# A change to a kernel

A Trainium2 kernel in raw Bass. Each change is traced through the code before it is run; then its result is given, and at the end why.

## The inputs

From the reference program:

~~~python
D_MODEL = 1024
BATCH = 1
SEQ = 512
DEPTH = 2
CHUNK = 64
Q_BLOCK = 128
CONV_K = 4
EPS = 1e-6
GLA_HEADS = 4
GLA_DK = 64
GLA_DV = 128
GLA_QK = GLA_HEADS * GLA_DK
GLA_WIDTH = GLA_HEADS * GLA_DV
GLA_GATE_RANK = 16
GLA_GATE_TEMP = 16.0
DIFF_HEADS = 4
DIFF_DH = 64
DIFF_DV = 2 * DIFF_DH
DIFF_QK = DIFF_HEADS * 2 * DIFF_DH
DIFF_WIDTH = DIFF_HEADS * DIFF_DV
MIX_WIDTH = GLA_WIDTH + DIFF_WIDTH
GLA_CONV_WIDTH = 2 * GLA_QK + GLA_WIDTH
SPLIT_SIZES = (GLA_QK, GLA_QK, GLA_WIDTH, GLA_GATE_RANK, GLA_WIDTH,
               DIFF_QK, DIFF_QK, DIFF_WIDTH, DIFF_WIDTH)
IN_WIDTH = 2 * GLA_QK + 2 * GLA_WIDTH + GLA_GATE_RANK + 2 * DIFF_QK + 2 * DIFF_WIDTH
DEPTH_2 = 1
CHUNK_2 = 128
A_WIDTH = D_MODEL
A_HEADS = 8
A_HEAD_DIM = A_WIDTH // A_HEADS
B_WIDTH = D_MODEL
B_GROUPS = 16
B_GROUP_DIM = B_WIDTH // B_GROUPS
CONV_WIDTH = 3
D_FF = ((8 * D_MODEL // 3 + 127) // 128) * 128
N_IN = 2 * A_WIDTH + 3 * B_WIDTH + 2 * D_MODEL
_drawn_inputs = setup_inputs
def setup_inputs(seed=0):
    out = dict(first_inputs(seed))
    for name, value in second_inputs(seed + 1).items():
        if name != "x":
            out[name + "_2"] = value
    return out
def setup_inputs(seed=0):
    import zlib
    import numpy as np
    out = dict(_drawn_inputs(seed))
    spreads = {}
    factors = {'norm_g': 7.128,
     'w_gk': 3.165,
     'b_gk': 8.0,
     'gla_norm_g': 8.0,
     'qn_g': 8.0,
     'kn_g': 8.0,
     'lam_q1': 5.909,
     'lam_k1': 4.574,
     'lam_q2': 4.798,
     'lam_k2': 6.183,
     'diff_norm_g': 8.0,
     'sgu_norm_2': 200.0,
     'sgu_b_2': 200.0,
     'ffn2_norm_2': 83.912,
     'ffn1_norm_2': 8.0,
     'ffn1_w_in_2': 2.867,
     'ffn1_w_out_2': 2.875,
     'mix_norm_2': 5.925}
    for name, (base, spread) in spreads.items():
        noise = np.random.default_rng([zlib.crc32(name.encode()), seed]).standard_normal(out[name].shape)
        drawn = base * np.exp(spread * noise) if base else spread * noise
        out[name] = __import__('jax').numpy.asarray(drawn.astype(out[name].dtype))
    for name, factor in factors.items():
        out[name] = (out[name] * factor).astype(out[name].dtype)
    return out
~~~

## The kernel

This version passes the check below. Parts that the changes do not touch are left out, as marked.

~~~python
import math
from contextlib import ExitStack
import numpy as np
import concourse.bass as bass
import concourse.mybir as mybir
F32 = mybir.dt.float32
F32R = mybir.dt.float32r
ALU = mybir.AluOpType
ACT = mybir.ActivationFunctionType
AX_X = mybir.AxisListType.X
P = 128
D = 1024
S = 512
KT = D // P
TB = S // P
EPS = 1e-6
LAYERS = 2
CHUNK = 64
NCH = S // CHUNK
HEADS = 4
DK = 64
RANK = 16
CONV_K = 4
GLA_QK = 256
# ... lines 25 to 28 left out
CW = 16 * P
# ... lines 30 to 40 left out
CHUNK0 = {"layer0": 0, "layer1": L_UNITS, "ffn1": 2 * L_UNITS}
CHUNK0["mixer"] = CHUNK0["ffn1"] + FFN_CHUNKS
CHUNK0["ffn2"] = CHUNK0["mixer"] + M_UNITS
STEPS = HEADS * TB
# ... lines 45 to 52 stand in the diff
             for j in range(n) for p in range(4)]
    after = {}
    def put(n, *stage):
        after.setdefault(n, []).append(stage)
# ... lines 57 to 102 left out
def build(nc, ins, out):
    ctx = ExitStack()
    with ctx:
        def sem(name):
            return ctx.enter_context(nc.semaphore(name))
# ... lines 108 to 115 left out
        def sb(name, shape, dt=F32):
# ... lines 117 to 120 left out
        ps = ctx.enter_context(nc.psum_tensor("ps", [P, 8, 512], F32))
        x = sb("x", [P, KT, S])
        xh = sb("xh", [P, KT, S], F32R)
        xl = sb("xl", [P, KT, S], F32R)
        raw = [sb(f"raw{u}", [P, CW]) for u in range(2)]
        wh = [sb(f"wh{u}", [P, CW], F32R) for u in range(2)]
        wl = [sb(f"wl{u}", [P, CW], F32R) for u in range(2)]
        ones = sb("ones", [P, P])
        ident = sb("ident", [P, P])
# ... lines 130 to 133 left out
        sumsq = sb("sumsq", [P, S])
        sq = sb("sq", [P, 2, S])
        tmp = sb("tmp", [P, 2, S])
# ... lines 137 to 139 left out
        mod = sb("mod", [P, LAYERS, 24])
        b_ada = sb("b_ada", [P, LAYERS, 24])
        norm_g = sb("norm_g", [P, LAYERS, KT])
        gains = sb("gains", [P, 4, KT])
        c_col = sb("c_col", [P, KT])
        c_act = sb("c_act", [P, KT])
        conv_w = sb("conv_w", [P, LAYERS, KT, CONV_K])
        conv2_w = sb("conv2_w", [P, KT, 3])
        sgu_g = sb("sgu_g", [P, KT])
        qk_g = sb("qk_g", [P, LAYERS, 2])
        qkg = sb("qkg", [P, LAYERS])
        lam_in = sb("lam_in", [P, LAYERS, 4, DK])
        lam_p = sb("lam_p", [P, LAYERS, 2, DK])
        lam_s = sb("lam_s", [P, LAYERS, 2])
        lam_e = sb("lam_e", [P, LAYERS, 2])
        neglam = sb("neglam", [P, LAYERS])
        o_g = sb("o_g", [P, LAYERS, 2, P])
        wgk = sb("wgk", [RANK + 1, LAYERS, GLA_QK])
        glr = sb("glr", [32, S])
        wr_raw = sb("wr_raw", [P, LAYERS, KT, RANK])
        arena = cursor[0]
        def place(name, shape, dt=F32):
            n = (4 * int(np.prod(shape[1:])) + 31) // 32 * 32
# ... lines 163 to 169 stand in the diff
        u_in = place("u_in", [P, KT, S + CONV_K - 1])
        at_conv = cursor[0]
        conv = place("conv", [P, KT, S])
        q = place("q", [P, HEADS, S])
        k_tok = place("k_tok", [P, TB, WIDTH])
        at_kf = cursor[0]
        kf = place("kf", [P, HEADS, S])
        at_v = cursor[0]
        v = place("v", [P, TB, WIDTH])
        at_zg = cursor[0]
        zg = place("zg", [P, TB, 2 * WIDTH])
        at_p = cursor[0]
        prob = place("prob", [P, 2, 2, S])
        attn_t = place("attn_t", [P, 2, S])
        at_od = cursor[0]
        o_diff = place("o_diff", [P, TB, WIDTH])
        ss_qk = place("ss_qk", [P, 2, TB, 8])
        r_qk = place("r_qk", [P, 2, TB, 8])
        nrq = place("nrq", [P, TB, 8])
        smax = place("smax", [P, 2, 2])
        nbias = place("nbias", [P, 2, 2])
        zs = place("zs", [P, 2, 2])
        rz = place("rz", [P, 2, 2])
        ss_o = place("ss_o", [P, 2, TB, HEADS])
        sd_o = place("sd_o", [P, 2, TB, HEADS])
        r_o = place("r_o", [P, 2, TB, HEADS])
        aend = place("aend", [P, 2, NCH])
# ... lines 197 to 204 left out
        o_gla = at("o_gla", [P, TB, WIDTH], F32, at_conv + 4 * S * 4)
        o = (o_gla, o_diff)
        acc_late = at("acc_late", [P, 4 * D], F32, at_zg)
        ada_late = [at(f"ada_late{n}", [P, D], F32, (at_od, at_od + 4 * D, at_v, at_v + 4 * D)[n])
                    for n in range(4)]
        cursor[0] = arena
        fh = place("fh", [P, FT, S], F32R)
        fl = place("fl", [P, FT, S], F32R)
        gate = place("gate", [P, 2, S])
        cursor[0] = arena
        at_v2 = cursor[0]
        v2 = place("v2", [P, TB, D])
        u2 = place("u2", [P, KT, S])
        bh = at("bh", [P, KT, S], F32R, at_v2)
        bl = at("bl", [P, KT, S], F32R, at_v2 + KT * S * 4)
        ah = place("ah", [P, KT, S], F32R)
        al = place("al", [P, KT, S], F32R)
        at_m = cursor[0]
        cv = place("cv", [P, KT, S])
        mh = at("mh", [P, KT, S], F32R, at_m)
        at_ml = cursor[0]
        ml = place("ml", [P, KT, S], F32R)
        ws_t = at("ws_t", [P, KT, P], F32, at_ml)
        bs = at("bs", [P, KT, P], F32, at_ml + 4096)
        v2_sq = at("v2_sq", [P, D], F32, at_ml + 8192)
        ss_v = at("ss_v", [P, 3, TB], F32, at_ml + 12288)
        gc = place("gc", [P, 2, S])
        tpad = place("tpad", [P, 2, S + 2])
        y = at("y", [P, KT, S], F32, arena)
        raw_landed = [sem(f"raw_landed{u}") for u in range(2)]
# ... lines 235 to 239 left out
        small_in = sem("small_in")
        x_in = sem("x_in")
        c_in = sem("c_in")
        mod_in = sem("mod_in")
        mod_ready = sem("mod_ready")
        xn_ready = sem("xn_ready")
# ... lines 246 to 258 stand in the diff
        lam_exp = sem("lam_exp")
        x_ready = sem("x_ready")
        sq_ready = sem("sq_ready")
# ... lines 262 to 332 left out
        for l in range(LAYERS):
            segments += [(ins[f"layer{l}_stream"], L_UNITS, CW)]
        segments += [(ins["ffn1_in_stream"], FT, CW), (ins["ffn1_out_stream"], 2 * KT, FW),
                     (ins["mixer_stream"], M_UNITS, CW),
                     (ins["ffn2_in_stream"], FT, CW), (ins["ffn2_out_stream"], 2 * KT, FW)]
        CHUNKS = sum(count for _, count, _ in segments)
        small = [
            (gains, ins["gains"]),
            (conv_w, ins["conv_w"]), (conv2_w, ins["conv2_w"]), (sgu_g, ins["sgu_g"]), (qk_g, ins["qk_g"]),
            (wr_raw, ins["w_lr"]),
        ]
        N_SMALL = 16 * (len(small) + 3 + LAYERS)
        @block.sync
        def _(sp):
            sp.dma_start(c_col[:], ins["c_col"]).then_inc(c_in, 16)
# ... lines 348 to 356 stand in the diff
                    sp.dma_start(raw[u][:, 0:size], dram[i * 2 + u]).then_inc(raw_landed[u], 16)
            chunk = 0
            for dram, count, size in segments:
                if chunk == 0:
                    with sp.Fori(0, count // 2 - 1) as i:
                        load_pair(dram[2:], size, i, 2)
                else:
                    with sp.Fori(0, count // 2) as i:
                        load_pair(dram, size, i, chunk)
                chunk += count
            for k in range(KT):
                sp.wait_ge(y_ready, k + 1)
                sp.dma_start(out[:, k], y[:, k]).then_inc(y_out, 16)
            sp.wait_ge(y_out, 16 * KT)
        @block.gpsimd
        def _(pool):
            nc.gpsimd.memset(ones[:], 1.0).then_inc(pool_step, 1)
# ... lines 374 to 380 stand in the diff
                                    pattern=[[-1, P]], channel_multiplier=1).then_inc(pool_step, 1)
            def split(size, i, chunk, u):
                pool.wait_ge(w_high, i * 2 + (chunk + u + 1))
                nc.gpsimd.tensor_tensor(wl[u][:, 0:size], raw[u][:, 0:size], wh[u][:, 0:size].bitcast(F32),
# ... lines 385 to 388 left out
                    for u in range(2):
                        split(size, i, chunk, u)
                chunk += count
# ... lines 392 to 408 stand in the diff
                ins_.then_inc(act_step, 1)
                act.wait_ge(act_step, chain[0])
            def take_high(chunk, i=0):
                if isinstance(i, int) and chunk >= CHUNKS:
                    return
                u = chunk % 2
                act.wait_ge(raw_landed[u], i * 16 + (16 * (chunk // 2) + 16))
# ... lines 416 to 421 stand in the diff
                la, k, col, _ = ADA_LATE_PIECES[n]
                if n >= 4:
                    act.wait_ge(late_used, n - 3)
                act.dma_start(ada_late[n % 4][:], ins["w_ada"][la, k, :, col:col + D]
# ... lines 426 to 436 left out
            def output_squares(n, unit, chunk, count):
                for j in range(count):
# ... lines 439 to 442 left out
                    if j < count - 1:
                        take_high(chunk + j + 2)
                        squares(n, (2 * j + 1,))
            def norm(n, splits=True):
                act.wait_ge(norm_ss, n + 1)
                nc.scalar.activation(norm_sd[:], ps[:, 6, 0:TB], ACT.Sqrt, bias=eps[:, 0:1],
                                     scale=1.0 / D).then_inc(norm_root, 1)
# ... lines 450 to 463 stand in the diff
                take_high(first + 1)
                if splits:
                    for k in range(KT):
                        high(f"norm{n}", k, xh[:, k])
            def high(name, k, dst):
                at_ = SPLIT0[name] + k
                act.wait_ge(tmp_ready, at_ + 1)
# ... lines 471 to 476 stand in the diff
                def empty(stage, j, t):
                    unit = unit0 + PART0[stage] + j
                    u = unit % 2
                    act.wait_ge(tile_done, 2 * unit + t + 1)
                    if t:
                        take_high(unit + 2)
                    bank = ps[:, 2 * u + t]
                    if stage == "conv":
                        dst = u_in[:, 2 * j + t, CONV_K - 1:]
                    elif stage == "q":
                        dst = q[:, 2 * j + t]
                    else:
                        dst = {"k": k_tok, "v": v, "z": zg}[stage][:, 2 * t:2 * t + 2, 256 * j:256 * j + 256]
                        bank = bank.rearrange("p (b c) -> p b c", b=2)
                    nc.scalar.activation(dst, bank, ACT.Copy).then_inc(banks_free[u], 1)
                def mix_highs(j):
                    g, tb = j // TB, j % TB
                    act.wait_ge(o_turned, l * 8 + j + 1)
                    nc.scalar.activation(xh[:, 4 * g:4 * g + 4, tb * P:tb * P + P],
                                         ps[:, 4 + j % 4].rearrange("p (h c) -> p h c", h=4),
                                         ACT.Copy).then_inc(mix_high, 1)
# ... lines 498 to 508 left out
                def copy_turned(s):
# ... lines 510 to 513 left out
                    nc.scalar.activation(attn_t[:, s % 2, 0:n], ps[:, 6, 0:n], ACT.Copy
                                         ).then_inc(at_copied, 1)
                def copy_o(s):
                    qb, h = s // HEADS, s % HEADS
                    act.wait_ge(pv_done, l * STEPS + s + 1)
                    nc.scalar.activation(o_diff[:, qb, h * P:h * P + P], ps[:, 7, 0:P],
                                         ACT.Copy).then_inc(o_copied, 1)
                for stage, *at_ in ORDER:
# ... lines 522 to 524 left out
                    elif stage == "lr":
                        act.wait_ge(glr_done, l + 1)
                        nc.scalar.activation(glr[0:RANK], ps[0:RANK, 4], ACT.Copy).then_inc(glr_copied, 1)
# ... lines 528 to 533 left out
                    elif stage == "conv_act":
                        for m in at_[0]:
                            act.wait_ge(conv_done, l * KT + m + 1)
                            nc.scalar.activation(conv[:, m], conv[:, m], ACT.Silu).then_inc(conv_act, 1)
# ... lines 538 to 550 left out
                    elif stage == "turn_v":
                        tb = at_[0]
                        act.wait_ge(gv_turned, l * TB + tb + 1)
                        nc.scalar.activation(gv[:, tb], ps[:, 4 + tb % 2], ACT.Copy).then_inc(gv_ready, 1)
                    elif stage == "read_out":
                        tb = at_[0]
                        act.wait_ge(gla_o, l * TB + tb + 1)
                        nc.scalar.activation(o_gla[:, tb].rearrange("p (a b c) -> p a b c", a=2, b=2),
                                             ps[:, 6:8, 0:256].rearrange("p b (a c) -> p a b c", a=2),
                                             ACT.Copy).then_inc(gla_copied, 1)
# ... lines 561 to 567 left out
                    elif stage == "turn_keys":
                        for h in range(HEADS):
                            act.wait_ge(k_turned, l * HEADS + h + 1)
                            nc.scalar.activation(kf[:, h], ps[:, 4 + h], ACT.Copy).then_inc(kf_ready, 1)
# ... lines 572 to 582 left out
                    elif stage == "z_act":
# ... lines 584 to 587 left out
                        nc.scalar.activation(part, part, ACT.Silu).then_inc(z_act, 1)
# ... lines 589 to 595 left out
            def ffn(name, n):
# ... lines 597 to 599 left out
                with act.Fori(0, FT // 2) as i:
                    for u in range(2):
                        act.wait_ge(tile_done, i * 4 + (2 * unit + 2 * u + 1))
                        act.wait_ge(tmp_ready, i * 2 + (split + u - 1))
                        nc.scalar.activation(gate[:, u], ps[:, 2 * u], ACT.Silu).then_inc(ff_gate, 1)
# ... lines 605 to 631 left out
            act.dma_start(ws_t[:], ins["sgu_w_t"]).then_inc(sgu_in, 16)
# ... lines 633 to 650 left out
            with act.Fori(0, M_CX // 2) as i:
                for u in range(2):
                    act.wait_ge(tile_done, i * 4 + (2 * unit + 2 * u + 1))
                    act.wait_ge(m_prod, i * 2 + (u + 1))
                    nc.scalar.activation(gc[:, u], ps[:, 2 * u], ACT.Copy).then_inc(m_gc, 1)
# ... lines 656 to 668 left out
            for j in range(KT):
# ... lines 670 to 677 left out
                act.sem_inc(banks_free[0], 2)
# ... lines 679 to 687 left out
        def _(pe):
# ... lines 689 to 697 left out
            def feature_unit(i, unit, chunk, u, moving):
                claim(i, unit, u)
                chunk_ready(i, chunk, u)
                for t in range(2):
                    mh_, ml_ = moving[t]
                    for k in range(KT):
                        cols = slice((t * KT + k) * P, (t * KT + k + 1) * P)
# ... lines 705 to 707 left out
            def token_block(u, tb):
                cols = slice(tb * P, tb * P + P)
                dst = ps[:, 2 * u + tb // 2, (tb % 2) * 256:(tb % 2) * 256 + 256]
# ... lines 711 to 724 left out
            def first_feature_unit(unit, chunk, moving, low0):
                claim(0, unit, 0)
                chunk_ready(0, chunk, 0)
                for k in range(KT):
                    pe.wait_ge(low_ready, low0 + k + 1)
                    for t in range(2):
                        cols = slice((t * KT + k) * P, (t * KT + k + 1) * P)
                        last = products(ps[:, t], (wh[0][:, cols], wl[0][:, cols]),
# ... lines 733 to 735 left out
            def first_token_unit(unit, chunk, low0):
                claim(0, unit, 0)
                chunk_ready(0, chunk, 0)
                for k in range(KT):
                    pe.wait_ge(low_ready, low0 + k + 1)
                    w = slice(k * 256, k * 256 + 256)
                    for tb in range(TB):
                        cols = slice(tb * P, tb * P + P)
                        dst = ps[:, tb // 2, (tb % 2) * 256:(tb % 2) * 256 + 256]
                        nc.tensor.matmul(dst, xh[:, k, cols], wh[0][:, w],
                                         start=(k == 0 and tb % 2 == 0), stop=False)
                        nc.tensor.matmul(dst, xl[:, k, cols], wh[0][:, w], start=False, stop=False)
                        last = nc.tensor.matmul(dst, xh[:, k, cols], wl[0][:, w], start=False,
# ... lines 749 to 752 left out
                with pe.Fori(0, count // 2) as i:
                    for u in range(2):
                        body(i, unit, chunk, u)
# ... lines 756 to 764 stand in the diff
                    nc.tensor.matmul(ps[:, 6, tb:tb + 1], sumsq[:, tb * P:tb * P + P], ones[:, 0:1],
                                     start=(tb == 0), stop=False)
                pe.wait_ge(sq_ready, (n + 1) * KT)
                for tb in range(TB):
                    last = nc.tensor.matmul(ps[:, 6, tb:tb + 1], sq[:, 1, tb * P:tb * P + P], ones[:, 0:1],
                                            start=False, stop=(tb == TB - 1))
                last.then_inc(norm_ss, 1)
            def norm_spread(n):
                pe.wait_ge(diag_ready, n + 1)
                nc.tensor.matmul(ps[:, 7], ones[:], sq[:, 1], start=True,
                                 stop=True).then_inc(norm_bc, 1)
            def norm(n):
                norm_sums(n)
                norm_spread(n)
            pe.wait_ge(consts, N_CONST)
# ... lines 780 to 801 stand in the diff
                    if (stage, j) == ("conv", 0):
                        if p == 0:
                            first_feature_unit(unit0, unit0, (xh, xl), SPLIT0[f"norm{l}"])
# ... lines 805 to 808 left out
                    if stage in ("conv", "q"):
                        for k in range(half * KT // 2, (half + 1) * KT // 2):
                            cols = slice((t * KT + k) * P, (t * KT + k + 1) * P)
                            last = products(ps[:, 2 * u + t], (wh[u][:, cols], wl[u][:, cols]),
# ... lines 813 to 815 left out
                    if half:
                        last.then_inc(tile_done, 1)
                out_unit = unit0 + L_UNITS - L_OUT
                def turn_output(j):
                    g, tb = j // TB, j % TB
                    pe.wait_ge(o_normed, l * 8 + j + 1)
                    for h in range(HEADS):
                        last = nc.tensor.transpose(ps[:, 4 + j % 4, h * P:h * P + P],
                                                   o[g][:, tb, h * P:h * P + P], ident[:])
                    last.then_inc(o_turned, 1)
                def first_out(ks):
                    for u in range(2):
                        for t in range(2):
                            for k in ks:
                                cols = slice((t * KT + k) * P, (t * KT + k + 1) * P)
                                last = products(ps[:, 2 * u + t], (wh[u][:, cols], wl[u][:, cols]),
                                                (xh[:, k], xl[:, k]), k == 0, k == KT - 1)
                            if ks[-1] == KT - 1:
# ... lines 834 to 884 left out
                for stage, *at_ in ORDER:
# ... lines 886 to 912 left out
                    elif stage == "turn_k":
                        pe.wait_ge(conv_act, l * KT + 4)
                        pe.wait_ge(decay_exp, 2 * l + 2)
                        for tb in range(TB):
                            for p in range(2):
                                c0 = (tb % 2) * 256 + p * P
                                last = nc.tensor.transpose(ps[:, 6 + tb // 2, c0:c0 + P],
                                                           conv[:, 2 + p, tb * P:tb * P + P], ident[:])
                        last.then_inc(gk_turned, 1)
                    elif stage == "turn_v":
# ... lines 923 to 927 left out
                        for h in range(HEADS):
                            last = nc.tensor.transpose(ps[:, 4 + tb % 2, h * P:h * P + P],
                                                       conv[:, 4 + h, tb * P:tb * P + P], ident[:])
# ... lines 931 to 938 left out
                    elif stage == "q_sums":
                        pe.wait_ge(q_sq, (l + 1) * HEADS)
                        pe.wait_ge(state_ready, (l + 1) * NCH)
                        for h in range(HEADS):
                            for tb in range(TB):
                                last = nc.tensor.matmul(ps[:, 5, tb * 8 + 2 * h:tb * 8 + 2 * h + 2],
# ... lines 945 to 951 stand in the diff
                                                        start=True, stop=True)
                        last.then_inc(q_ss, 1)
                    elif stage == "turn_keys":
                        pe.wait_ge(k_normed, l + 1)
                        pe.wait_ge(gla_copied, (l + 1) * TB)
                        for h in range(HEADS):
                            for tb in range(TB):
                                last = nc.tensor.transpose(ps[:, 4 + h, tb * P:tb * P + P],
                                                           k_tok[:, tb, h * P:h * P + P], ident[:])
# ... lines 961 to 990 left out
            def ffn(name, n):
# ... lines 992 to 1000 left out
                def output_tile(i, m, low0=None):
                    claim(i, unit, m)
                    for half in range(2):
                        pe.wait_ge(w_ready, i * 4 + (chunk + 2 * m + half + 1))
                        for kk in range(FH):
# ... lines 1006 to 1008 left out
                            cols = slice(kk * P, kk * P + P)
# ... lines 1010 to 1061 left out
        def _(dve):
            chain = [0]
            def link(ins_):
                chain[0] = chain[0] + 1
                ins_.then_inc(dve_step, 1)
                dve.wait_ge(dve_step, chain[0])
            def low(name, k, dst, hi):
                at_ = SPLIT0[name] + k
                dve.wait_ge(high_ready, at_ + 1)
                nc.vector.tensor_tensor(dst, tmp[:, k % 2], hi.bitcast(F32), ALU.subtract).then_inc(low_ready, 1)
# ... lines 1072 to 1075 left out
            def add_square(n, m):
# ... lines 1077 to 1084 left out
                if m == KT - 2:
                    dve.wait_ge(sq_used, at_ + 1)
                    dve.sem_inc(sumsq_ready, 1)
            def norm_head(n):
                dve.wait_ge(norm_root, n + 1)
                dve.sem_inc(sq_used, 1)
# ... lines 1091 to 1094 left out
            def norm(n, gain, shift=None):
# ... lines 1096 to 1098 left out
                for k in range(KT):
# ... lines 1100 to 1106 left out
                    if shift is None:
                        nc.vector.scalar_tensor_tensor(out=tmp[:, k % 2], in0=x[:, k],
                                                       scalar=gain[:, k:k + 1], in1=ps[:, 7],
                                                       op0=ALU.mult, op1=ALU.mult).then_inc(tmp_ready, 1)
                    else:
                        link(nc.vector.tensor_tensor(tmp[:, k % 2], x[:, k], ps[:, 7], ALU.mult))
                        nc.vector.tensor_scalar(tmp[:, k % 2], tmp[:, k % 2], gain[:, k:k + 1],
                                                shift[:, k:k + 1], ALU.mult, ALU.add).then_inc(tmp_ready, 1)
# ... lines 1115 to 1118 left out
            def residual(n, unit, scale_of, whole_unit):
                for m in range(KT):
# ... lines 1121 to 1125 left out
                    nc.vector.scalar_tensor_tensor(out=x[:, m], in0=ps[:, 2 * u + t], scalar=scale_of(m),
                                                   in1=x[:, m], op0=ALU.mult, op1=ALU.add
                                                   ).then_inc(x_ready, 1)
                    dve.wait_ge(x_ready, (n - 1) * KT + m + 1)
                    dve.sem_inc(banks_free[u], 2 if whole_unit else 1)
            for u in range(2):
                dve.sem_inc(banks_free[u], 2)
# ... lines 1133 to 1135 left out
            for h in range(2):
                rows = slice(h * 64, h * 64 + 64)
                nc.vector.memset(inchunk[rows, h:h + 1], 1.0 / 16).then_inc(consts, 1)
# ... lines 1139 to 1145 stand in the diff
                if before is None:
                    ins_ = nc.vector.tensor_scalar(dst, w, c_act[:, k:k + 1], None, ALU.mult)
                else:
                    dve.wait_ge(used, before)
# ... lines 1150 to 1168 stand in the diff
            def rank_zeros():
                link(nc.vector.memset(wr_h[:].bitcast(F32), 0.0))
                link(nc.vector.memset(wr_l[:].bitcast(F32), 0.0))
            def rank_weights(l):
                link(nc.vector.tensor_copy(wr_h[:, :, 0:RANK], wr_raw[:, l]))
                nc.vector.tensor_tensor(wr_l[:, :, 0:RANK], wr_raw[:, l], wr_h[:, :, 0:RANK].bitcast(F32),
# ... lines 1175 to 1177 left out
            def spread_x(ks):
                for k in ks:
                    nc.vector.tensor_tensor(xn[:, k], x[:, k], ps[:, 7], ALU.mult).then_inc(xn_ready, 1)
            def first_low(k):
                dve.wait_ge(high_ready, k + 1)
                nc.vector.tensor_tensor(xl[:, k], tmp[:, k % 2], xh[:, k].bitcast(F32), ALU.subtract
                                        ).then_inc(low_ready, 1)
# ... lines 1185 to 1200 stand in the diff
                if k >= 2:
                    dve.wait_ge(low_ready, k - 1)
                nc.vector.tensor_scalar(tmp[:, k % 2], xn[:, k], mod[:, 0, 8 + k:9 + k], mod[:, 0, k:k + 1],
                                        ALU.mult, ALU.add).then_inc(tmp_ready, 1)
# ... lines 1205 to 1210 left out
            dve.wait_ge(small_in, N_SMALL)
            nc.vector.tensor_tensor(qkg[:], qk_g[:, :, 0], qk_g[:, :, 1], ALU.mult).then_inc(dve_step, 1)
            nc.vector.tensor_tensor(lam_p[:], lam_in[:, :, 0:4:2], lam_in[:, :, 1:4:2], ALU.mult
# ... lines 1214 to 1218 left out
            link(nc.vector.tensor_scalar(qkg[:], qkg[:], DK ** -0.5, None, ALU.mult))
            nc.vector.tensor_reduce(lam_s[:], lam_p[:], AX_X, ALU.add).then_inc(lam_ready, 1)
            for l in range(LAYERS):
                link(nc.vector.tensor_scalar(o_g[:, l, 1], o_g[:, l, 1], 1.0 - lam_init(l), None, ALU.mult))
            for l in range(LAYERS):
                unit0 = UNIT0[f"layer{l}"]
                if l:
                    norm(l, mod[:, l, 8:16], mod[:, l, 0:8])
                if l == 0:
                    dve.wait_ge(lam_exp, 1)
                    for ll in range(LAYERS):
                        link(nc.vector.scalar_tensor_tensor(out=neglam[:, ll:ll + 1], in0=lam_e[:, ll, 1:2],
                                                            scalar=-lam_init(ll), in1=lam_e[:, ll, 0:1],
                                                            op0=ALU.add, op1=ALU.subtract))
# ... lines 1233 to 1262 left out
                def combine(s):
# ... lines 1264 to 1268 left out
                    nc.vector.scalar_tensor_tensor(out=prob[:, s % 2, 0, 0:n], in0=prob[:, s % 2, 0, 0:n],
                                                   scalar=rz[:, s % 2, 0:1], in1=prob[:, s % 2, 1, 0:n],
                                                   op0=ALU.mult, op1=ALU.add).then_inc(attn_ready, 1)
# ... lines 1272 to 1278 left out
                for stage, *at_ in ORDER:
                    if stage == "ada":
                        if l == 0:
# ... lines 1282 to 1286 left out
                            if n == ADA_LATE - 1:
                                dve.wait_ge(late_used, ADA_LATE)
                                dve.sem_inc(ada_sum, 1)
# ... lines 1290 to 1312 left out
                    elif stage == "outer":
# ... lines 1314 to 1317 left out
                        for p in range(2):
                            if c == 0:
                                ins_ = nc.vector.tensor_copy(states[:, 0, p], ps[:, 4, p * 256:p * 256 + 256])
                            else:
                                ins_ = nc.vector.scalar_tensor_tensor(
                                    out=states[:, c, p], in0=states[:, c - 1, p], scalar=aend[:, p, c:c + 1],
                                    in1=ps[:, 4 + c % 2, p * 256:p * 256 + 256], op0=ALU.mult, op1=ALU.add)
# ... lines 1325 to 1327 left out
                    elif stage == "gla_ss":
                        dve.wait_ge(gla_copied, l * TB + at_[0] + 1)
                        head_sums(0, at_[0])
                        if at_[0] == TB - 1:
                            dve.sem_inc(o_var, 1)
                    elif stage == "q_squares":
                        for h in range(HEADS):
                            copied("q", h // 2, h % 2)
                            nc.vector.tensor_tensor((sq, tmp)[h // 2][:, h % 2], q[:, h], q[:, h], ALU.mult
# ... lines 1337 to 1339 left out
                    elif stage == "k_sums":
# ... lines 1341 to 1343 left out
                        link(nc.vector.tensor_reduce(ss_qk[:, 0].rearrange("p b g -> p (b g)"),
                                                     k_sq[:].rearrange("p b (g d) -> p (b g) d", d=DK),
                                                     AX_X, ALU.add))
                    elif stage == "qk_norm":
                        dve.wait_ge(q_ss, l + 1)
# ... lines 1349 to 1356 stand in the diff
                        keys = k_tok[:].rearrange("p b (g d) -> p (b g) d", d=DK)
                        rk = r_qk[:, 0].rearrange("p b g -> p (b g)").unsqueeze(2)
                        nc.vector.tensor_tensor(keys, keys, rk.to_broadcast([P, TB * 8, DK]), ALU.mult
# ... lines 1360 to 1372 left out
                    elif stage == "gated":
                        g, tb = at_
                        if g == 1 and tb == 0:
                            dve.sem_inc(o_var, 1)
# ... lines 1377 to 1384 left out
                if l + 1 < LAYERS:
# ... lines 1386 to 1388 left out
                residual(l + 1, unit0 + L_UNITS - L_OUT, lambda m: mod[:, l, 16 + m:17 + m], False)
            def ffn(name, n, gain):
# ... lines 1391 to 1393 left out
                with dve.Fori(0, FT // 2) as i:
                    for u in range(2):
# ... lines 1396 to 1401 left out
                        dve.sem_inc(banks_free[u], 2)
# ... lines 1403 to 1413 left out
            dve.sem_inc(m_prod, 2)
# ... lines 1415 to 1419 left out
            dve.sem_inc(m_root_in, 1)
# ... lines 1421 to 1424 left out
            dve.sem_inc(m_vn, 1)
            unit += M_V + M_U
            for j in range(M_CX):
# ... lines 1428 to 1431 left out
                dve.sem_inc(banks_free[u], 2)
                dve.sem_inc(m_prod, 1)
# ... lines 1434 to 1440 left out
            for h in range(KT):
# ... lines 1442 to 1447 left out
                dve.sem_inc(sgu_free, 1)
                nc.vector.tensor_tensor(tmp[:, h % 2], tmp[:, h % 2], u2[:, h], ALU.mult).then_inc(tmp_ready, 1)
# ... lines 1450 to 1452 left out
            for m in range(KT):
# ... lines 1454 to 1459 left out
                dve.sem_inc(banks_free[u], 1)
                low("gb", m, bl[:, m], bh[:, m])
            unit += M_GB
            for j in range(KT):
# ... lines 1464 to 1468 left out
                dve.sem_inc(banks_free[1], 2)
                nc.vector.tensor_tensor(tmp[:, j % 2], gc[:, 0], gc[:, 1], ALU.add).then_inc(tmp_ready, 1)
                dve.wait_ge(tmp_ready, SPLIT0["merge"] + j + 1)
                dve.sem_inc(m_sig_used, 2)
# ... lines 1473 to 1496 left out
def kernel(x, c, w_ada, b_ada, norm_g, w_in, conv_w, w_gk, b_gk, gla_norm_g, qn_g, kn_g, lam_q1, lam_k1,
# ... lines 1498 to 1520 left out
    at, cols = 0, {}
    for name, n in (("gq", 256), ("gk", 256), ("gv", 512), ("lr", RANK), ("gz", 512), ("dq", 512),
                    ("dk", 512), ("dv", 512), ("dz", 512)):
        cols[name] = slice(at, at + n)
# ... lines 1525 to 1542 left out
    ins = {name: nc.dram_tensor(name, a.shape, F32, kind="ExternalInput").ap() for name, a in arrays.items()}
# ... lines 1544 to 1547 left out
~~~

## The check

Each version is built for the chip and then run in the instruction-level simulator with its race detector on. The run must end, and the outputs must be finite and agree with the reference within bounds. A version can fail by a data race, a semaphore race, a deadlock, NaN or inf, wrong values, a read of memory that it has not written, or a refusal by the build. The simulator fills memory that was never written with NaN and refuses most reads of bytes that still belong to an earlier tile. The race detector takes semaphore waits and drains, with what follows from them, as order. Queue order serves between TensorE's matmuls and transposes, except in the row-tile case below; on another engine it does not order a compute instruction's write after an earlier compute instruction's read, whatever the distance. It also counts as data races, when nothing orders them, two engines on one PSUM bank and 32-partition quadrant, reads included; two matmuls from different row tiles of one tiling mode into one bank and quadrant; and two Pool instructions in which different Q7 cores both read or both write the same 16 partitions, the cores being counted from each operand's start partition. A wait on an engine's compute instruction covers its earlier compute instructions. Most reads of SBUF or PSUM bytes last written under another tensor's name are refused, padding included.

## Change 1, to the kernel above

~~~diff
--- before.py
+++ after.py
@@ -45,8 +45,7 @@
 ADA_LATE_PIECES = [(0, k, 2 * D, 0) for k in range(KT)] + \
                   [(1, k, part * D, (1 + part) * D) for k in range(KT) for part in range(3)]
 ADA_LATE = len(ADA_LATE_PIECES)
-ADA_PE = (0, 1, 3, 5)
-ADA_DVE = (2, 4, 6, 7)
+ADA_COLS = 4
 def layer_order():
     parts = [("part", stage, j, p) for stage, n in
              (("conv", L_CONV), ("q", L_Q), ("k", L_K), ("v", L_V), ("z", L_Z))
@@ -163,7 +162,7 @@
             t = at(name, shape, dt, cursor[0])
             cursor[0] += n
             return t
-        acc = place("ada_acc", [P, 2 * D])
+        c_wide = place("c_wide", [P, KT, 32])
         ada_w = [place(f"ada_w{k}", [P, 2 * D]) for k in range(KT)]
         xn = place("xn", [P, KT, S])
         cursor[0] = arena
@@ -246,13 +245,14 @@
         ada_landed = [sem(f"ada_landed{k}") for k in range(KT)]
         late_landed = [sem(f"late_landed{n}") for n in range(4)]
         late_used = sem("late_used")
-        ada_used = sem("ada_used")
         consts = sem("consts")
         dve_step = sem("dve_step")
         act_step = sem("act_step")
         pool_step = sem("pool_step")
         c_ready = sem("c_ready")
         ada_sum = sem("ada_sum")
+        ada_rows = sem("ada_rows")
+        rows_copied = sem("rows_copied")
         ada_cols = sem("ada_cols")
         ada_read = sem("ada_read")
         lam_ready = sem("lam_ready")
@@ -348,9 +348,9 @@
             sp.dma_start(x[:], ins["x_t"]).then_inc(x_in, 16)
             for k in range(KT):
                 sp.dma_start(ada_w[k][:], ins["w_ada"][0, k, :, 0:2 * D]).then_inc(ada_landed[k], 16)
-                if k == 1:
-                    sp.dma_start(raw[0][:], ins["layer0_stream"][0]).then_inc(raw_landed[0], 16)
-            sp.dma_start(raw[1][:], ins["layer0_stream"][1]).then_inc(raw_landed[1], 16)
+                if k in (0, 5):
+                    u = k // 5
+                    sp.dma_start(raw[u][:], ins["layer0_stream"][u]).then_inc(raw_landed[u], 16)
             def load_pair(dram, size, i, chunk):
                 for u in range(2):
                     sp.wait_ge(w_ready, i * 2 + (chunk + u - 1))
@@ -374,7 +374,8 @@
             nc.gpsimd.memset(ident[:], 0.0).then_inc(pool_step, 1)
             nc.gpsimd.memset(later[:], 1.0 / 16).then_inc(pool_step, 1)
             nc.gpsimd.memset(glr[:], 1.0).then_inc(pool_step, 1)
-            pool.wait_ge(pool_step, 4)
+            nc.gpsimd.memset(c_wide[:], 0.0).then_inc(pool_step, 1)
+            pool.wait_ge(pool_step, 5)
             nc.gpsimd.affine_select(out=ident[:], in_=ident[:], compare_op=ALU.not_equal, fill=1.0, base=0,
                                     pattern=[[-1, P]], channel_multiplier=1).then_inc(pool_step, 1)
             nc.gpsimd.affine_select(out=later[:], in_=later[:], compare_op=ALU.is_gt, fill=0.0, base=0,
@@ -392,17 +393,18 @@
         N_CONST = 10
         @block.scalar
         def _(act):
-            act.dma_start(b_ada[:], ins["b_ada"]).then_inc(mod_in, 16)
-            act.dma_start(norm_g[:], ins["norm_g"]).then_inc(mod_in, 16)
-            for dst, src in small:
-                act.dma_start(dst[:], src).then_inc(small_in, 16)
-            act.dma_start(lam_in[:], ins["lam"].to_broadcast([P, LAYERS * 4 * DK])
-                          .rearrange("p (l a d) -> p l a d", l=LAYERS, a=4)).then_inc(small_in, 16)
-            act.dma_start(o_g[:], ins["o_g"].to_broadcast([P, LAYERS * 2 * P])
-                          .rearrange("p (l a d) -> p l a d", l=LAYERS, a=2)).then_inc(small_in, 16)
-            act.dma_start(wgk[0:RANK], ins["w_gk"]).then_inc(small_in, 16)
-            for l in range(LAYERS):
-                act.dma_start(wgk[RANK:RANK + 1, l], ins["b_gk"][l:l + 1]).then_inc(small_in, 16)
+            def small_loads():
+                act.dma_start(b_ada[:], ins["b_ada"]).then_inc(mod_in, 16)
+                act.dma_start(norm_g[:], ins["norm_g"]).then_inc(mod_in, 16)
+                for dst, src in small:
+                    act.dma_start(dst[:], src).then_inc(small_in, 16)
+                act.dma_start(lam_in[:], ins["lam"].to_broadcast([P, LAYERS * 4 * DK])
+                              .rearrange("p (l a d) -> p l a d", l=LAYERS, a=4)).then_inc(small_in, 16)
+                act.dma_start(o_g[:], ins["o_g"].to_broadcast([P, LAYERS * 2 * P])
+                              .rearrange("p (l a d) -> p l a d", l=LAYERS, a=2)).then_inc(small_in, 16)
+                act.dma_start(wgk[0:RANK], ins["w_gk"]).then_inc(small_in, 16)
+                for l in range(LAYERS):
+                    act.dma_start(wgk[RANK:RANK + 1, l], ins["b_gk"][l:l + 1]).then_inc(small_in, 16)
             chain = [0]
             def link(ins_):
                 chain[0] += 1
@@ -416,6 +418,8 @@
                 nc.scalar.activation(wh[u][:], raw[u][:], ACT.Copy).then_inc(w_high, 1)
             act.wait_ge(c_in, 16)
             nc.scalar.activation(c_act[:], c_col[:], ACT.Silu).then_inc(c_ready, 1)
+            act.wait_ge(pool_step, 5)
+            nc.scalar.activation(c_wide[:, :, 0], c_col[:], ACT.Silu).then_inc(c_ready, 1)
             def late_load(n):
                 if n >= ADA_LATE:
                     return
@@ -450,14 +454,14 @@
                 first = (0, CHUNK0["layer1"], CHUNK0["ffn1"], CHUNK0["mixer"], CHUNK0["ffn2"], CHUNKS)[n]
                 if n == 0:
                     take_high(first)
+                    take_high(first + 1)
+                    act.wait_ge(ada_rows, 1)
+                    nc.scalar.activation(tmp[:, 0], ps[:, 4], ACT.Copy).then_inc(rows_copied, 1)
+                    act.wait_ge(mod_ready, 1)
                     for k in range(KT):
                         act.wait_ge(xn_ready, k + 1)
-                        if k == 0:
-                            act.wait_ge(mod_ready, 1)
                         nc.scalar.activation(xh[:, k], xn[:, k], ACT.Identity, bias=mod[:, 0, k:k + 1],
                                              scale=mod[:, 0, 8 + k:9 + k]).then_inc(high_ready, 1)
-                        if k == 1:
-                            take_high(first + 1)
                     act.wait_ge(lam_ready, 1)
                     nc.scalar.activation(lam_e[:], lam_s[:], ACT.Exp).then_inc(lam_exp, 1)
                     return
@@ -471,6 +475,7 @@
                 nc.scalar.activation(dst, tmp[:, k % 2], ACT.Copy).then_inc(high_ready, 1)
             act.wait_ge(consts, N_CONST)
             squares(0)
+            small_loads()
             for l in range(LAYERS):
                 unit0 = UNIT0[f"layer{l}"]
                 norm(l)
@@ -756,9 +761,11 @@
             both_x = [(xh, xl), (xh, xl)]
             def ada_tile(k):
                 pe.wait_ge(ada_landed[k], 16)
-                for m in range(16):
-                    nc.tensor.matmul(ps[:, 4, m:m + 1], ada_w[k][:, m * P:m * P + P], c_act[:, k:k + 1],
-                                     start=(k == ADA_PE[0] and m == 0), stop=False)
+                for b in range(ADA_COLS):
+                    last = nc.tensor.matmul(ps[32 * b:32 * b + 32, 4], c_wide[:, k], ada_w[k][:, b * S:b * S + S],
+                                            start=(k == 0), stop=(k == KT - 1))
+                if k == KT - 1:
+                    last.then_inc(ada_rows, 1)
             def norm_sums(n):
                 pe.wait_ge(sumsq_ready, n + 1)
                 for tb in range(TB):
@@ -780,22 +787,19 @@
             for l in range(LAYERS):
                 unit0 = UNIT0[f"layer{l}"]
                 if l == 0:
-                    pe.wait_ge(c_ready, 1)
-                    ada_tile(ADA_PE[0])
-                    ada_tile(ADA_PE[1])
+                    pe.wait_ge(c_ready, 2)
+                    ada_tile(0)
                     norm_sums(0)
-                    ada_tile(ADA_PE[2])
+                    ada_tile(1)
                     norm_spread(0)
-                    ada_tile(ADA_PE[3])
+                    for k in range(2, KT):
+                        ada_tile(k)
+                    pe.wait_ge(rows_copied, 1)
+                    for i in range(TB):
+                        last = nc.tensor.transpose(ps[:, 5, i * P:i * P + P], tmp[:, 0, i * P:i * P + P], ident[:])
+                    last.then_inc(ada_cols, 1)
                 else:
                     norm(l)
-                if l == 0:
-                    for half in range(2):
-                        pe.wait_ge(ada_sum, half + 1)
-                        for m in range(8 * half, 8 * half + 8):
-                            last = nc.tensor.matmul(ps[:, 4, m:m + 1], acc[:, m * P:m * P + P], ones[:, 0:1],
-                                                    start=False, stop=(m == 15))
-                    last.then_inc(ada_cols, 1)
                 def part(stage, j, p):
                     unit = unit0 + PART0[stage] + j
                     u, t, half = unit % 2, p // 2, p % 2
@@ -945,7 +949,7 @@
                                                         (sq, tmp)[h // 2][:, h % 2, tb * P:tb * P + P],
                                                         inhalf[:], start=True, stop=True)
                         if l == 0:
-                            pe.wait_ge(ada_sum, 3)
+                            pe.wait_ge(ada_sum, 1)
                             for m in range(32):
                                 last = nc.tensor.matmul(ps[:, 5, 64 + m:65 + m],
                                                         acc_late[:, m * P:m * P + P], ones[:, 0:1],
@@ -1139,7 +1143,7 @@
                 nc.vector.memset(inhalf[rows, h:h + 1], 1.0).then_inc(consts, 1)
             for i, value in enumerate((EPS, 64 * EPS, 1.0)):
                 nc.vector.memset(eps[:, i:i + 1], value).then_inc(consts, 1)
-            dve.wait_ge(pool_step, 6)
+            dve.wait_ge(pool_step, 7)
             nc.vector.memset(later[64:128, 0:64], 0.0).then_inc(consts, 1)
             dve.wait_ge(consts, N_CONST)
             def ada_piece(dst, w, k, used, before):
@@ -1150,19 +1154,10 @@
                     ins_ = nc.vector.scalar_tensor_tensor(out=dst, in0=w, scalar=c_act[:, k:k + 1],
                                                           in1=dst, op0=ALU.mult, op1=ALU.add)
                 ins_.then_inc(used, 1)
-            def ada_first(ks):
-                for k in ks:
-                    dve.wait_ge(ada_landed[k], 16)
-                    for half in range(2):
-                        cols = slice(half * D, half * D + D)
-                        done = 2 * ADA_DVE.index(k) + half
-                        ada_piece(acc[:, cols], ada_w[k][:, cols], k, ada_used,
-                                  None if k == ADA_DVE[0] else done - 1)
-                        if k == ADA_DVE[-1]:
-                            dve.wait_ge(ada_used, done + 1)
-                            dve.sem_inc(ada_sum, 1)
             def modulation(l, mod_part, sums):
-                link(nc.vector.tensor_tensor(mod[:, l, mod_part], sums, b_ada[:, l, mod_part], ALU.add))
+                shape = dict(b=4) if l == 0 and mod_part.start == 0 else dict(b=1)
+                link(nc.vector.tensor_tensor(mod[:, l, mod_part].rearrange("p (b i) -> p b i", **shape), sums,
+                                             b_ada[:, l, mod_part].rearrange("p (b i) -> p b i", **shape), ALU.add))
                 if mod_part.start == 0:
                     link(nc.vector.scalar_tensor_tensor(out=mod[:, l, 8:16], in0=mod[:, l, 8:16], scalar=1.0,
                                                         in1=norm_g[:, l], op0=ALU.add, op1=ALU.mult))
@@ -1185,16 +1180,12 @@
             dve.wait_ge(c_ready, 1)
             for m in range(KT - 1):
                 add_square(0, m)
-            ada_first((2,))
             norm_head(0)
-            ada_first((4,))
             dve.wait_ge(norm_bc, 1)
-            spread_x(range(0, 4))
-            ada_first((6, 7))
-            spread_x(range(4, KT))
+            spread_x(range(KT))
             dve.wait_ge(mod_in, 32)
             dve.wait_ge(ada_cols, 1)
-            modulation(0, slice(0, 16), ps[:, 4, 0:16])
+            modulation(0, slice(0, 16), ps[:, 5].rearrange("p (i b r) -> p b i r", i=4, b=4)[:, :, :, 0])
             dve.sem_inc(mod_ready, 1)
             dve.wait_ge(xn_ready, KT)
             for k in range(KT):
@@ -1349,8 +1340,8 @@
                         nc.vector.tensor_copy(ss_qk[:, 1].rearrange("p b g -> p (b g)"), ps[:, 5, 0:32]
                                               ).then_inc(qk_var, 1)
                         if l == 0:
-                            modulation(0, slice(16, 24), ps[:, 5, 64:72])
-                            modulation(1, slice(0, 24), ps[:, 5, 72:96])
+                            modulation(0, slice(16, 24), ps[:, 5, 64:72].unsqueeze(1))
+                            modulation(1, slice(0, 24), ps[:, 5, 72:96].unsqueeze(1))
                         dve.wait_ge(qk_root, l + 1)
                         link(nc.vector.reciprocal(r_qk[:], r_qk[:]))
                         link(nc.vector.tensor_scalar(nrq[:], r_qk[:, 1], -1.0, None, ALU.mult))
~~~

### Trace

1. Hunks in order.
   - `ADA_PE`/`ADA_DVE` become `ADA_COLS = 4`.
   - `acc` (8192 B) becomes `c_wide` [P, 8, 32] (1024 B), so `ada_w` and `xn` move down 7168 B.
   - Semaphore `ada_used` goes; `ada_rows` and `rows_copied` arrive.
   - Sync: `raw[0]` is loaded after k = 0, `raw[1]` after k = 5.
   - Pool: a fifth memset; its wait becomes 5.
   - ACT: small loads become a function called after `squares(0)`; a second Silu fills `c_wide[:, :, 0]`; `norm(0)` copies bank 4 to `tmp[:, 0]`.
   - PE: `ada_tile` writes four 32-partition strips of bank 4, then transposes go into bank 5; the `ada_sum` wait drops from 3 to 1.
   - DVE: `pool_step` wait 7; `ada_first` removed; `modulation` reshaped.

2. Arena bytes, relative to `arena`. `c_wide` is 0..1024, `ada_w[k]` starts at 1024 + 8192k, so `ada_w[6]` is 50176..58368, `ada_w[7]` 58368..66560, and `xn` 66560..82944. Later tenants: `u_in` 0..16480, `v` 57440..65632, `zg` and `acc_late` 65632..82016, `prob` from 82016. The total does not grow. The opening writers, Pool's memset and the `ada_w` loads, do not overlap.

3. Can a later tenant land on `ada_w` or `c_wide` before PE has read them? `ada_late[2]` and `ada_late[3]` occupy 57440..65632, over `ada_w[6]` and `ada_w[7]`, which PE now reads. In the layer loop, ACT first runs `norm(0)`, which holds `act.wait_ge(ada_rows, 1)`. That increment is on the last matmul of k = 7, and the Trainium skill (TensorE) says matmuls complete in program order, so it covers every read. ACT's `u_in` writes and the late loads of the layer loop follow it. The late loads' call sites are left out. DVE's writes to `acc_late` in the stage loop follow `dve.wait_ge(ada_cols, 1)`. `xn` under `acc_late` is read by ACT, and `first_low` waits on `high_ready`. These overlaps are ordered on the printed lines.

4. `pool_step`: memsets of `ones`, `ident`, `later`, `glr`, `c_wide` bring it to 5; only after `pool.wait_ge(pool_step, 5)` come the two affine selects, giving 7. ACT's wait for 5 therefore means all five memsets, since no select can count earlier. DVE's 7 matches the full count. Thus the Silu into column 0 of `c_wide` follows the zero fill, and columns 1..31 hold zeros under the right name.

5. `c_ready`: two increments, both from ACT. DVE waits 1 for `c_act`, PE waits 2 for `c_wide`. Can the second Silu satisfy DVE's wait before `c_act`? ScalarE is strict FIFO with the `c_act` instruction first, so 1 means `c_act` is written. Closed.

6. Matmul shapes: `c_wide[:, k]` is [128, 32], the moving `ada_w[k][:, b*512:b*512+512]` is [128, 512], the output is `ps[32b:32b+32, 4]`, [32, 512], one bank. Output starts are 0, 32, 64, 96, legal column tiles; K = 128 leaves one row tile only. Does `start=(k == 0)` for b = 1 erase b = 0's sum? The Trainium skill's PSUM page makes the cleared region the bank times the quadrants written; each b owns one quadrant. At k = 0 all four start, at k = 4 they add, at k = 7 they stop. The interposed `norm_sums` and `norm_spread` use banks 6 and 7. The accumulation survives.

7. Values. Partition 32b of bank 4 holds outputs 512b + n; the other 31 rows of each strip are finite zeros, and all 512 columns are written, so the 128-partition copy reads no unwritten word. Transpose i puts `tmp[q, i*128 + p]` at `ps[p, 5, i*128 + q]`. With q = 32b this is output (4b + i)*128 + p. The view `"p (i b r) -> p b i r"` at r = 0 picks column i*128 + 32b, shape [P, 4, 4]. `mod[:, 0, 0:16]` as `"p (b i)"` with b = 4 puts it at 4b + i, which is the old column m. For slices 16:24 of layer 0 and 0:24 of layer 1, b = 1 gives [P, 1, 8] and [P, 1, 24], matching `unsqueeze(1)`. The numbers agree. One PSUM input on DVE is legal.

8. `tmp[:, 0]`: ACT writes it, PE reads it after `rows_copied`, DVE overwrites it in the k loop. DVE has then passed `ada_cols`, attached to the last transpose, so all four reads are over. Does `squares(0)` use `tmp`? That body is left out; the printed `norm_sums` takes `sumsq` and `sq`, and nothing printed places `tmp` there.

9. PSUM banks between engines. ACT reads bank 4 while PE waits on `rows_copied`; DVE at that time may read bank 7. DVE reads bank 5 in `modulation` after `ada_cols`; PE's `first_feature_unit` waits `low_ready`, which DVE raises after `modulation`, so that unit and what PE issues after it are ordered. Reuse of bank 4 by the rank product has `rows_copied` behind it on PE. No two engines meet in a bank on these lines.

10. Is there a cycle? PE: `c_ready` 2, tile 0, `norm_sums` needs `sumsq_ready` from DVE and ACT's squares; tile 1, `norm_spread` needs `diag_ready`, whose `norm_head` needs ACT's `norm_root`. ACT raises `norm_root` before its two `take_high` waits, which need only unconditional sync loads: u = 0 // 5 = 0 and u = 5 // 5 = 1, each landing 16. ACT then waits `ada_rows`; PE needs nothing more from ACT for that. The copy releases the transposes, these release `ada_cols`, and DVE gives `mod_ready`. DVE's `mod_in` wait needs `small_loads`, issued before `norm(0)`; `small_in` is likewise filled before any printed wait could hold ACT. No cycle.

11. Removed code: `ada_first` took its `ada_landed` waits and the `ada_used` chain along, all tied to `acc`. `ada_sum` is left with the single increment after `late_used`, and PE's wait is now 1. `spread_x(range(KT))` still follows `norm_bc`. Moving the `mod_ready` wait ahead of the xn loop loses nothing, since DVE issues all spreads earlier.

12. Weighing: no printed line yields a fault. The riskiest new access is ACT's late loads landing on `ada_w[6]` and `ada_w[7]`, now PE operands; `act.wait_ge(ada_rows, 1)` closes it for loads in the layer loop. The remaining doubt lies in left-out lines and an unusual column-tiled fp32 matmul. The version is expected to pass.

Verdict before the run: it passes the check (chance of passing: 85 in 100).

### Result

The version passed the check. It also gave the right result on a Trainium2 chip.

## Why change 1 passed

A near version deadlocked:

~~~text
DeadlockException: Deadlock detected!
simulate(): machine quiescent with 47 timeline(s) still parked — deadlock:
  core 0 I-2773: parked on SemWait { wait: SyncWait { sync_type: semaphore, id: 132, ant_name: Some("ada_sum"), wait_mode: sem_ge_imm, wait_value: Some(3), wait_reg: None }, receive_overhead_ns: 29 }
  core 0 I-398: parked on SemWait { wait: SyncWait { sync_type: semaphore, id: 102, ant_name: Some("w_high"), wait_mode: sem_ge_reg, wait_value: None, wait_reg: Some("Pool_tmp_395") }, receive_overhead_ns: 35 }
[cut]
~~~

From that version to this one:

~~~diff
--- before.py
+++ after.py
@@ -950,5 +950,5 @@
                                                         inhalf[:], start=True, stop=True)
                         if l == 0:
-                            pe.wait_ge(ada_sum, 3)
+                            pe.wait_ge(ada_sum, 1)
                             for m in range(32):
                                 last = nc.tensor.matmul(ps[:, 5, 64 + m:65 + m],
~~~

The place most easily broken is the count on `ada_sum`. Before the change `ada_first` raised it twice, one `dve.sem_inc(ada_sum, 1)` per half when `k == ADA_DVE[-1]`, and the "ada" stage raised it once more after `dve.wait_ge(late_used, ADA_LATE)`. That made the 3 for which PE waited in "q_sums". The change deletes `ada_first`, so the only printed increment left is the late one, and `pe.wait_ge(ada_sum, 1)` is the count that it can meet. It still orders the matmuls on `acc_late` after the last late piece.

The near version differs in that line alone: it kept `pe.wait_ge(ada_sum, 3)`. Its message has I-2773 parked on `ada_sum` with `wait_value: Some(3)`, and the simulator reports a deadlock. The instruction parked on `w_high`, with a Pool register, is likely Pool's `split`, held up downstream. The rule comes from the code: a wait can pass only if the remaining increments add up to its value.

The new column strips hold because each `start=(k == 0)` matmul writes one 32-partition quadrant of bank 4, and the PSUM page confines the clearing to the quadrants written.

The trace in hindsight. The forecast was right. Step 11 decided it: it counts one `ada_sum` increment left against a wait of 1, though step 12 names the late loads as the riskiest access instead. One clause is false: step 10 says that `small_in` is filled before any printed wait could hold ACT, but `small_loads()` stands after ACT's waits on `c_in`, on `pool_step` and on `consts`, and after `squares(0)`. No cycle follows from those three waits, since DVE's wait on `small_in` comes after its printed increments of `consts`. Step 3 left the late loads' call sites open and step 8 the body of `squares`; step 11's statement that `spread_x` precedes the `mod_ready` wait rests on printed lines. The simulator and chip passes settle the doubt in step 12 about the "column-tiled fp32 matmul": the version gave the right result on both. The passes also leave no failure at the places that steps 3 and 8 could not read.

To carry over. When a change deletes a block that increments a semaphore, recount every remaining increment of it and compare the total with each wait value that stays, including waits far from the deleted block.
